# A change to a kernel

A Trainium2 kernel in raw Bass. Each change is traced through the code before it is run; then its result is given, and at the end why.

## The inputs

From the reference program:

~~~python
D_MODEL = 1024
BATCH = 1
SEQ = 512
DEPTH = 2
DEC_BATCH = 8
DEC_SEQ = 1
PAST_LEN = 4096
PAGE_SIZE = 128
N_AB = (DEPTH + 1) // 2
N_C = DEPTH // 2
EPS = 1e-6
D_A = D_MODEL // 2
CONV_W = 31
H_B = 4
D_BV = D_MODEL // 2
D_BK = D_BV // 2
DK_B = D_BK // H_B
DV_B = D_BV // H_B
GATE_RANK = 16
GATE_TAU = 16.0
GLA_CHUNK = 64
D_IN_AB = 2 * D_A + 2 * D_BK + 2 * D_BV + GATE_RANK
H_C = 16
D_NOPE = 64
D_ROPE = 32
D_V = 64
R_Q = 384
R_KV = 256
D_IN_C = R_Q + R_KV + D_ROPE
ROPE_BASE = 10000.0
MLA_SCALE = (D_NOPE + D_ROPE) ** -0.5
Q_BLOCK = 128
H_P = 8
N_KEYS = 128
N_EXPERTS = N_KEYS * N_KEYS
D_KEY = 256
D_HALF = D_KEY // 2
TOPK = 16
PEER_BLOCK = 128
kernel_name = 'hybrid_conv_gla_mla_peer_step'
~~~

The reference program's inputs, by name, type and shape:

~~~text
x_prompt: float32 [1, 512, 1024]
x_sample: float32 [8, 1, 1024]
cache_ckv: float32 [1, 320, 128, 256]
cache_kpe: float32 [1, 320, 128, 32]
state_conv: float32 [1, 8, 30, 512]
state_gla: float32 [1, 8, 4, 64, 128]
page_table: int32 [8, 32]
ab_norm: float32 [1, 1024]
ab_w_in: float32 [1, 1024, 2576]
conv_w: float32 [1, 31, 512]
conv_b: float32 [1, 512]
conv_ln_g: float32 [1, 512]
conv_ln_b: float32 [1, 512]
gla_w_gate: float32 [1, 16, 256]
gla_b_gate: float32 [1, 256]
gla_head_g: float32 [1, 128]
ab_w_out: float32 [1, 1024, 1024]
c_norm: float32 [1, 1024]
c_w_in: float32 [1, 1024, 672]
c_q_norm: float32 [1, 384]
c_kv_norm: float32 [1, 256]
c_w_q_b: float32 [1, 384, 1536]
c_w_uk: float32 [1, 256, 16, 64]
c_w_uv: float32 [1, 256, 16, 64]
c_w_out: float32 [1, 1024, 1024]
ffn_norm: float32 [2, 1024]
peer_w_q: float32 [2, 1024, 2048]
peer_keys: float32 [2, 8, 2, 128, 128]
peer_u: float32 [2, 16384, 1024]
peer_v: float32 [2, 16384, 1024]
final_norm: float32 [1024]
~~~

## The kernel

This version passes the check below. Parts that the changes do not touch are left out, as marked.

~~~python
from contextlib import ExitStack
import itertools
import numpy as np
import concourse.bass as bass
from concourse import mybir
F32 = mybir.dt.float32
I32 = mybir.dt.int32
U32 = mybir.dt.uint32
ALU = mybir.AluOpType
ACT = mybir.ActivationFunctionType
AX = mybir.AxisListType
D_MODEL, SEQ, DEC_BATCH, PAST_LEN, PAGE = 1024, 512, 8, 4096, 128
EPS = 1e-6
D_A, CONV_W, H_B, D_BV, D_BK, DK_B, DV_B, GATE_RANK = 512, 31, 4, 512, 256, 64, 128, 16
GATE_TAU = 16.0
D_IN_AB = 2 * D_A + 2 * D_BK + 2 * D_BV + GATE_RANK
H_C, D_NOPE, D_ROPE, D_V, R_Q, R_KV = 16, 64, 32, 64, 384, 256
# ... lines 18 to 20 left out
H_P, N_KEYS, D_KEY, D_HALF, TOPK = 8, 128, 256, 128, 16
N_EXPERTS = N_KEYS * N_KEYS
KC = D_MODEL // 128
# ... lines 24 to 33 left out
def bc(ap, shape):
    return ap.to_broadcast(shape)
# ... lines 36 to 40 left out
    def sem(name):
        made.append(nc.alloc_semaphore(prefix + name))
        return made[-1]
# ... lines 44 to 46 left out
K_AT, Q_AT, V_AT = 2 * D_A + D_BK, 2 * D_A, 2 * D_A + 2 * D_BK
PADDED = SEQ + 32
def even_layer(nc, w, out, ident, x_sb):
    with ExitStack() as ctx:
        def sb(name, shape, dt=F32):
            return ctx.enter_context(nc.sbuf_tensor("a_" + name, shape, dt))
        sem = signals(nc, ctx, "a_")
        w_in = sb("w_in", [128, KC, D_IN_AB])
        w_out = w_in[:, :, 0:D_MODEL]
# ... lines 56 to 67 left out
        def state(c, g, rows=slice(0, 128)):
# ... lines 69 to 85 left out
        own_row = sb("own_row", [128, DEC_BATCH])
# ... lines 87 to 119 left out
        ps = [ctx.enter_context(nc.psum_tensor(f"a_ps{i}", [128, 1024], F32)) for i in range(4)]
        half = TOK // 2
# ... lines 122 to 157 left out
        N_SMALL = 6
# ... lines 159 to 563 left out
        def _(pe):
# ... lines 565 to 629 left out
            def sample_rows():
                pe.wait_ge(gate_act, 4)
                for k in range(KC):
                    for j in range(4):
                        src = w_in[:, k, V_AT:V_AT + D_MODEL].rearrange("p (a j v) -> p j a v", a=2, j=4)[:, j]
                        last = nc.tensor.matmul(ps[3][32 * j:32 * j + 32, 0:256], xT[:, k, SEQ:PADDED], src, start=(k == 0), stop=(k == KC - 1))
                last.then_inc(smp_rows_ps, 1)
            def level(l):
# ... lines 638 to 643 left out
                for cp in range(2):
# ... lines 645 to 647 left out
                    for c in (2 * cp, 2 * cp + 1):
                        for h in range(H_B):
                            rows = slice(64 * (h % 2), 64 * (h % 2) + 64)
# ... lines 651 to 653 left out
            def turn_keys():
# ... lines 655 to 660 left out
                for h in range(H_B):
                    rows = slice(64 * (h % 2), 64 * (h % 2) + 64)
# ... lines 663 to 673 left out
            def outputs(t):
# ... lines 675 to 678 left out
                for h in range(H_B):
                    rows = slice(64 * (h % 2), 64 * (h % 2) + 64)
# ... lines 681 to 702 left out
            def sample_outer(g):
# ... lines 704 to 709 left out
                for b in range(2):
                    for h in (2 * g, 2 * g + 1):
                        at, rows = slice(32 * h, 32 * h + DEC_BATCH), slice(64 * (h % 2), 64 * (h % 2) + 64)
# ... lines 713 to 715 left out
            def sample_read():
                pe.wait_ge(skv_used, 2)
                pe.wait_ge(q_own_ready, 2)
                for b in range(DEC_BATCH):
                    for h in range(H_B):
                        rows = slice(64 * (h % 2), 64 * (h % 2) + 64)
# ... lines 722 to 830 left out
RING = 8
GROUP = 2
# ... lines 833 to 840 left out
def peer_layer(nc, w, layer, ident, x_sb, out=None):
    with ExitStack() as ctx:
        def sb(name, shape, dt=F32):
            return ctx.enter_context(nc.sbuf_tensor(f"p{layer}_{name}", shape, dt))
        def psum(name, shape):
            return ctx.enter_context(nc.psum_tensor(f"p{layer}_{name}", shape, F32))
        sem = signals(nc, ctx, f"p{layer}_")
        rows = sb("rows", [128, RING, 2 * D_MODEL])
        w_q = sb("w_q", [128, H_P, KC, D_KEY])
        keysT = sb("keysT", [128, 2 * H_P * N_KEYS])
        gain = sb("gain", [128, D_MODEL])
        eps = sb("eps", [128, 1])
        iota16 = sb("iota16", [128, TOPK])
        spread = sb("spread", [DEC_BATCH, 128])
        own_row = sb("own_row", [128, DEC_BATCH])
        low_half = sb("low_half", [128, 2])
# ... lines 857 to 897 left out
        turn = psum("turn", [128, D_MODEL])
        q_bank = psum("q_bank", [128, 512])
        s_bank = psum("s_bank", [128, 512])
# ... lines 901 to 916 left out
        SMP_SLOT = TOPK * SMP_AT
# ... lines 918 to 925 left out
        def _(sp):
# ... lines 927 to 935 left out
            if out:
# ... lines 937 to 939 left out
                for e, t in enumerate(END_ORDER):
                    sp.wait_ge(y_ready, e + 1)
                    dst = out["y_prompt"][0, 128 * t:128 * t + 128, :] if t < NT else out["y_sample"][:, 0, :]
# ... lines 943 to 945 left out
        def _(pool):
# ... lines 947 to 950 left out
            def gather(slot, at):
                if slot >= RING:
                    pool.wait_ge(rows_used, slot - RING + 1)
                nc.gpsimd.indirect_dma_start(out=rows[:, slot % RING, :], out_offset=None, in_=w[f"peer_uv{layer}"],
                                             in_offset=bass.IndirectOffsetOnAxis(ap=at, axis=0)).then_inc(rows_in[slot % RING], 16)
# ... lines 956 to 969 left out
        def _(act):
# ... lines 971 to 986 left out
            def smp_xT_out():
                act.wait_ge(smp_xT_ps, 1)
                act.wait_ge(zeroed, 2)
                src = turn[:, :].rearrange("p (k n) -> p k n", k=KC)[:, :, 0:DEC_BATCH]
# ... lines 991 to 1109 left out
        def _(dve):
# ... lines 1111 to 1240 left out
            def sample_slots():
                for g in range(H_P // GROUP):
                    slot = SMP_SLOT + GROUP * g
# ... lines 1244 to 1263 left out
            for n in range(NW):
# ... lines 1265 to 1270 left out
                for g in range(GROUPS):
                    slot = first_slot(n) + GROUP * g
# ... lines 1273 to 1313 left out
        def _(pe):
# ... lines 1315 to 1393 left out
            for n in range(NW):
# ... lines 1395 to 1401 left out
                for g in range(GROUPS):
# ... lines 1403 to 1415 left out
                    if g == 4 and n in (SMP_FIRST, SMP_SECOND):
                        transpose_q(smp_query_no(n - SMP_FIRST))
# ... lines 1418 to 1429 stand in the diff
            return ctx.enter_context(nc.sbuf_tensor("c_" + name, shape, dt))
        sem = signals(nc, ctx, "c_")
        N_IN = KC * D_IN_C
        NU = H_C * NT
        arena = sb("arena", [128, N_IN + 4 * D_MODEL])
# ... lines 1435 to 1437 left out
        w_out = arena[:, 0:KC * D_MODEL].rearrange("p (k n) -> p k n", k=KC)
# ... lines 1439 to 1442 left out
        past, carved = smp["past"], itertools.accumulate((0, H_C * SEQ, 3 * H_C * 128, 2 * NT * SEQ, NT * H_C * D_V, 4 * SEQ, 3 * SEQ, 3 * SEQ))
        kT_at, wqx_at, pT_at0, v_at, sm_at, qT_at, cqT_at, carved_end = carved
        kT = past[:, kT_at:wqx_at].rearrange("p (h n) -> p h n", h=H_C)
        w_qx = past[:, wqx_at:pT_at0].rearrange("p (k n) -> p k n", k=3)
        v = past[:, v_at:sm_at].rearrange("p (t n) -> p t n", t=NT)
        sm = past[:, sm_at:qT_at].rearrange("p (b n) -> p b n", b=4)
# ... lines 1449 to 1458 stand in the diff
        cos2 = sb("cos2", [128, NT + 1, D_ROPE])
        sin2 = sb("sin2", [128, NT + 1, D_ROPE])
        turn_q = sb("turn_q", [128, 2, SEQ])
        mask = sb("mask", [128, SEQ])
# ... lines 1463 to 1466 left out
        ckvT = latent[:, 0:2 * SEQ].rearrange("p (c n) -> p c n", c=2)
        cq = latent[:, 2 * SEQ:2 * SEQ + 2 * R_Q].rearrange("p (b n) -> p b n", b=2)
# ... lines 1469 to 1474 stand in the diff
        rot = sb("rot", [128, 2, D_ROPE])
        rot_q = sb("rot_q", [128, 2, 4, D_ROPE])
        cqT_smp = sb("cqT_smp", [128, 3, 32])
        junk = past[:, sm_at:qT_at]
        low = sb("low", [128, 4])
        sums = sb("sums", [128, 4])
        ps = [ctx.enter_context(nc.psum_tensor(f"c_ps{i}", [128, 1024], F32)) for i in range(4)]
# ... lines 1482 to 1484 left out
        small_in, norm_in, table_in, table_ready, ids_ps, ids_ready, wqx_in, wuk_in, wuv_in, wout_in = sem("small_in"), sem("norm_in"), sem("table_in"), sem("table_ready"), sem("ids_ps"), sem("ids_ready"), sem("wqx_in"), sem("wuk_in"), sem("wuv_in"), sem("wout_in")
# ... lines 1486 to 1491 left out
        s_ps, max_ready, e_ready, sum_inv, p_ready, pT_ps, pT_ready, pv_ps, o_used, y_ps, y_used = (sem(n) for n in (
            "s_ps", "max_ready", "e_ready", "sum_inv", "p_ready", "pT_ps", "pT_ready", "pv_ps", "o_used", "y_ps", "y_used"))
# ... lines 1494 to 1500 stand in the diff
            return ps[0] if t % 2 == 0 else ps[2]
        def k_at(g):
            return ps[3] if g % 2 == 0 else ps[2]
        @block.sync
        def _(sp):
# ... lines 1506 to 1517 stand in the diff
            sp.dma_start(w_qx, w["w_qx"].rearrange("(k p) n -> p k n", p=128)).then_inc(wqx_in, 16)
            for t in range(NT + 1):
# ... lines 1520 to 1528 left out
            sp.dma_start(w_out, w["c_w_out"][0].rearrange("(k p) n -> p k n", p=128)).then_inc(wout_in, 16)
            sp.wait_ge(stores[0], 32 * (NT // 2 + 1))
            sp.wait_ge(stores[1], 32 * (NT // 2))
        @block.gpsimd
        def _(pool):
# ... lines 1534 to 1540 stand in the diff
            pool.wait_ge(pT_ps, NU)
            pool.wait_ge(pv_ps, H_C // 2)
            for b in range(PAST_BUFS):
                gather_past(nc, w, smp, b)
        @block.scalar
        def _(act):
            def mean_square(t):
# ... lines 1548 to 1551 left out
                nc.scalar.activation(xs[0:n, t % 2, :], x_sb[0:n, t, :], ACT.Square, scale=D_MODEL ** -0.5, accum_out=rstd[0:n, t % 2:t % 2 + 1]).then_inc(sq_ready, 1)
                act.wait_ge(sq_ready, t + 1)
                nc.scalar.activation(rstd[0:n, t % 2:t % 2 + 1], rstd[0:n, t % 2:t % 2 + 1], ACT.Sqrt, bias=eps[0:n, :]).then_inc(root_ready, 1)
            def latent_squares(t):
# ... lines 1556 to 1560 left out
                nc.scalar.activation(junk[0:n, 512:512 + R_KV], z_at(t)[0:n, 512:512 + R_KV], ACT.Square, scale=R_KV ** -0.5, accum_out=rstd2[0:n, t % 2, 1:2]).then_inc(zsq_ready, 1)
                act.wait_ge(zsq_ready, t + 1)
                nc.scalar.activation(rstd2[0:n, t % 2, :], rstd2[0:n, t % 2, :], ACT.Sqrt, bias=eps[0:n, :]).then_inc(zroot_ready, 1)
            def latent_out(t):
                act.wait_ge(latT_ps, t + 1)
                lat, rope = ps[1][:, 512:768].rearrange("p (c n) -> p c n", c=2), ps[1][:, 768:896]
                if t == NT:
                    nc.scalar.copy(smp["ckvT"][:], lat[:, :, 0:DEC_BATCH])
                    nc.scalar.copy(smp["kpeT"][:], rope[0:32, 0:DEC_BATCH]).then_inc(rope_copied, 2)
# ... lines 1570 to 1625 left out
        def _(dve):
# ... lines 1627 to 1655 left out
            def cq_out(t):
                n = rows_of(t)
                dve.wait_ge(latT_ps, t + 1)
                dst = cqT[:, :, cols_of(t)] if t < NT else cqT_smp[:, :, 0:n]
# ... lines 1660 to 1663 left out
            def sample_rope():
# ... lines 1665 to 1667 left out
                nc.vector.tensor_tensor(rot_q[:, 0], qs[:, :, 64:96], bc(cos2[:, NT, :].unsqueeze(1), [128, 4, D_ROPE]), ALU.mult).then_inc(qp_step, 1)
                nc.vector.tensor_tensor(rot_q[:, 1], qs[:, :, 96:128], bc(sin2[:, NT, :].unsqueeze(1), [128, 4, D_ROPE]), ALU.mult).then_inc(qp_step, 1)
                dve.wait_ge(qp_step, 2)
                nc.vector.tensor_tensor(smp["qp4"][:], bc(rot_q[:, 0].unsqueeze(2), [128, 4, 4, D_ROPE]), bc(rot_q[:, 1].unsqueeze(2), [128, 4, 4, D_ROPE]), ALU.add).then_inc(qp_step, 1)
            def q_out(h):
# ... lines 1673 to 1675 left out
                nc.vector.tensor_tensor(qT[:, h % 3, :], ps[1][:, 0:512], turn_q[:, h % 2, :], ALU.mult).then_inc(q_ready, 1)
            def masked_max(i):
# ... lines 1678 to 1681 left out
                nc.vector.tensor_tensor_reduce(sm[:, i % 4, 0:keys], s_at[i % 4][:, 0:keys], mask[:, SEQ - keys:SEQ], -MLA_SCALE, 3.0e38,
                                               ALU.add, ALU.min, low[:, i % 4:i % 4 + 1]).then_inc(max_ready, 1)
# ... lines 1684 to 1687 left out
                dve.wait_ge(sum_inv, i + 1)
                nc.vector.tensor_scalar(sm[:, i % 4, 0:keys], sm[:, i % 4, 0:keys], sums[:, i % 4:i % 4 + 1], None, ALU.mult).then_inc(p_ready, 1)
            def o_out(a):
# ... lines 1691 to 1700 stand in the diff
            turn_in(1)
            dve.wait_ge(small_in, 16 * N_SMALL)
            dve.wait_ge(consts, 3)
# ... lines 1704 to 1742 left out
        def _(pe):
# ... lines 1744 to 1795 left out
            def sample_queries():
# ... lines 1797 to 1799 left out
                for part in range(2):
                    for k in range(3):
                        for j in range(4):
                            dst = qs_at[32 * j:32 * j + 32].rearrange("p (i o n) -> p i o n", i=4, o=2)[:, :, part ^ (j % 2)]
                            src = w_qx[:, k].rearrange("p (i j o n) -> p j i o n", i=4, j=4, o=2)[:, j, :, part]
# ... lines 1805 to 1835 left out
            def weighted(a):
# ... lines 1837 to 1841 left out
                for b in range(NT):
                    for odd in range(2):
                        h, at = 2 * a + odd, (P_STRIDE + 128) * b
                        last = nc.tensor.matmul(o_at[64 * odd:64 * odd + 64, 128 * b:SEQ], v[:, b, 64 * h:64 * h + 64], p_at[h % 3][:, at:at + SEQ - 128 * b],
# ... lines 1846 to 1854 stand in the diff
            turn_rows(2)
            turn_latents(0)
# ... lines 1857 to 1890 left out
            for t in range(NT):
# ... lines 1892 to 1895 left out
                for b in range(2):
                    for k in range(KC):
                        if b == 0 and t == 0 and k == KC - 1:
                            pe.wait_ge(o_used, H_C // 2)
                        last = nc.tensor.matmul(ps[t % 2][:, 512 * b:512 * b + 512], oT[:, k, cols_of(t)], w_out[:, k, 512 * b:512 * b + 512], start=(k == 0), stop=(k == KC - 1))
                last.then_inc(y_ps, 1)
def latent_sample(nc, w, ident, x_sb, smp):
    B, NQ = DEC_BATCH, 4
    BUFS, KEYS_8, PIECES = PAST_BUFS, PAST_PIECE, PAST_PIECES
# ... lines 1905 to 1911 stand in the diff
            return ctx.enter_context(nc.sbuf_tensor("d_" + name, shape, dt))
        sem = signals(nc, ctx, "d_")
# ... lines 1914 to 1936 stand in the diff
        self_pT = sb("self_pT", [128, M])
        m1 = sb("m1", [128, 2])
        mx = sb("mx", [1, M])
        nmx = sb("nmx", [1, 4, M])
        nbias = sb("nbias", [128, 1])
        sums = sb("sums", [128, 2])
# ... lines 1943 to 1948 left out
        turn = [ctx.enter_context(nc.psum_tensor(f"d_turn{i}", [128, 1024], F32)) for i in range(2)]
        s_bank = ctx.enter_context(nc.psum_tensor("d_s", [128, 2 * KEYS], F32))
        m_bank = ctx.enter_context(nc.psum_tensor("d_m", [128, 512], F32))
# ... lines 1952 to 1954 left out
        def group(j):
            return slice(M * j, M * j + M)
# ... lines 1957 to 1959 left out
        qnT_ps, qnT_ready, ql_ps, ql_ready, qp_ps, qp_ready, self_ps, self_ready = (sem(n) for n in (
            "qnT_ps", "qnT_ready", "ql_ps", "ql_ready", "qp_ps", "qp_ready", "self_ps", "self_ready"))
        turn_ps, turn_act, turn_dve, s_ps = sem("turn_ps"), sem("turn_act"), sem("turn_dve"), sem("s_ps")
        max_ready, m1_ready, m1T_ps, mx_ready, nmx_ready, bias_ps, bias_ready, e_ready, self_e_ready = (sem(n) for n in (
            "max_ready", "m1_ready", "m1T_ps", "mx_ready", "nmx_ready", "bias_ps", "bias_ready", "e_ready", "self_e_ready"))
        self_turn_ps, self_pT_ready, total_ps, total_ready, inv_ready, o_ps, o_used, fold_ps, olT_ready = (sem(n) for n in (
# ... lines 1966 to 1984 stand in the diff
            sp.dma_start(fold[:], w["fold"]).then_inc(fold_in, 16)
            sp.dma_start(fold_h[:], w["fold_h"]).then_inc(fold_in, 16)
            sp.wait_ge(ql_ps, 1)
            sp.dma_start(w_uv, w["c_w_uv"][0].rearrange("(k p) h n -> p k (h n)", p=128)).then_inc(uv_in, 16)
            sp.wait_ge(o_ps, B - 2)
            sp.dma_start(w_out, w["c_w_out"][0].rearrange("(k p) n -> p k n", p=128)).then_inc(wout_in, 16)
        @block.gpsimd
        def _(pool):
# ... lines 1993 to 1995 left out
            for b in range(BUFS, B):
                pool.wait_ge(o_ps, b - BUFS + 1)
                gather_past(nc, w, smp, b)
        @block.scalar
        def _(act):
            act.wait_ge(qnT_ps, 1)
            for odd in range(2):
                rows = slice(64 * odd, 64 * odd + 64)
                nc.scalar.copy(qnT[rows].rearrange("p (i j) b -> p i j b", j=2),
                               turn[1][rows, 512:1024].rearrange("p (i j o n) -> p o i j n", i=4, j=2, o=2)[:, odd, :, :, 0:B]).then_inc(qnT_ready, 1)
            def latent_queries_out():
                act.wait_ge(ql_ps, 1)
                for twin in range(2):
                    for odd in range(2):
                        nc.scalar.copy(qlT[:, :, :, H_C * twin:H_C * twin + H_C].rearrange("p c b (a o) -> p o c a b", o=2)[:, odd],
                                       s_bank[:, 512 * odd:512 * odd + 128].rearrange("p (c a b) -> p c a b", c=2, a=8)).then_inc(ql_ready, 1)
# ... lines 2012 to 2016 left out
            def exps(b):
# ... lines 2018 to 2024 left out
                nc.scalar.activation(sc[:], s_bank[:, :], ACT.Exp, bias=nbias[:], scale=MLA_SCALE, accum_out=sums[:, 0:1]).then_inc(e_ready, 1)
                nc.scalar.activation(self_e[:, 0:B], self_s[:, b, :], ACT.Exp, bias=nbias[:], scale=MLA_SCALE, accum_out=sums[:, 1:2]).then_inc(self_e_ready, 1)
            def weights_out(b):
                for half in range(2):
                    act.wait_ge(turn_ps, turn_count(*weights_use(b), half))
                    nc.scalar.copy(pT[:, NQ * half:NQ * half + NQ, :].rearrange("p g n -> p (g n)"), bank(1, half)).then_inc(turn_act, 1)
                act.wait_ge(self_turn_ps, b + 1)
                nc.scalar.copy(self_pT[:], self_turned[:, 0:M]).then_inc(self_pT_ready, 1)
# ... lines 2033 to 2048 left out
            for j in range(4):
                nc.scalar.copy(y_row[:, 256 * j:256 * j + 256], turn[0][32 * j:32 * j + B, 0:256]).then_inc(y_rows, 1)
        @block.vector
        def _(dve):
            dve.wait_ge(qp_ps, 1)
            src = turn[1][:, 0:512].rearrange("p (h n) -> p n h", h=H_C)[:, 0:B]
# ... lines 2055 to 2070 stand in the diff
                    nc.vector.tensor_copy(buf(g)[:, half, :], bank(0, half)).then_inc(turn_dve, 1)
            def partial_max(b):
                dve.wait_ge(s_ps, 2 * (b + 1))
                nc.vector.tensor_reduce(m1[:, 0:1], s_bank[:, :], AX.X, ALU.max).then_inc(max_ready, 1)
# ... lines 2075 to 2078 left out
            def largest(b):
# ... lines 2080 to 2084 left out
                nc.vector.tensor_scalar(nmx[:], bc(mx[:].unsqueeze(1), [1, 4, M]), -MLA_SCALE, None, ALU.mult).then_inc(nmx_ready, 1)
            def normed(b):
                dve.wait_ge(total_ps, b + 1)
                nc.vector.tensor_reduce(total[:], total_cols, AX.X, ALU.add).then_inc(total_ready, 1)
# ... lines 2089 to 2093 left out
                    dve.wait_ge(fold_ps, b)
                nc.vector.tensor_scalar(o_n[:], o_bank[:, 0:R_KV], inv[:], None, ALU.mult).then_inc(o_used, 1)
            def folded(b):
# ... lines 2097 to 2103 stand in the diff
                if b:
                    largest(b - 1)
                page_out(b, 3)
# ... lines 2107 to 2117 left out
            for n in range(2):
                dve.wait_ge(y_rows, 2 * n + 2)
                at = slice(512 * n, 512 * n + 512)
                nc.vector.tensor_tensor(x_sb[0:B, NT, at], x_sb[0:B, NT, at], y_row[:, at], ALU.add).then_inc(y_used, 1)
        @block.tensor
        def _(pe):
# ... lines 2124 to 2129 left out
            def latent_queries():
                pe.wait_ge(uk_in, 16)
                for h in range(H_C):
                    rows = slice(64 * (h % 2), 64 * (h % 2) + 64)
# ... lines 2134 to 2137 left out
            def self_scores():
                pe.wait_ge(ql_ready, 4)
                for b in range(B):
                    dst = m_bank[0:M, b:b + 1]
                    for c in range(2):
                        nc.tensor.matmul(dst, qlT[:, c, b, :], smp["ckvT"][:, c, b:b + 1], start=(c == 0), stop=False)
                    last = nc.tensor.matmul(dst, qp_self[:, b, :], smp["kpeT"][:, b:b + 1], start=False, stop=True)
# ... lines 2145 to 2183 stand in the diff
                if b:
                    pe.wait_ge(olT_ready, b)
                nc.tensor.transpose(m1_row, m1[:, 1:2], ident[:]).then_inc(m1T_ps, 1)
# ... lines 2187 to 2191 left out
            def turn_weights(b):
                pe.wait_ge(e_ready, b + 1)
                for half in range(2):
# ... lines 2195 to 2197 left out
                    last.then_inc(turn_ps, 1)
# ... lines 2199 to 2201 left out
                nc.tensor.transpose(self_turned, self_e[:], ident[:]).then_inc(self_turn_ps, 1)
            def total_sums(b):
# ... lines 2204 to 2206 left out
                nc.tensor.matmul(total_cols, fold[:], sums[:], start=True, stop=True).then_inc(total_ps, 1)
            def weighted(b):
# ... lines 2209 to 2212 left out
                for q in range(G):
                    for j in range(4):
                        slot = NQ * (4 * (q // 4) + j) + q % 4
                        nc.tensor.matmul(o_bank[group(j), 0:R_KV], pT[:, q, group(j)], latent(b, slot), start=(q == 0), stop=(q == G - 1 and j > 0))
                nc.tensor.matmul(o_bank[group(0), 0:R_KV], self_pT[:], smp_rows(b), start=False, stop=True).then_inc(o_ps, 1)
            def smp_rows(b):
                return smp["ckv"][:]
            def fold_heads(b):
                pe.wait_ge(o_used, b + 1)
                if b:
                    pe.wait_ge(olT_ready, b)
                for c in range(2):
# ... lines 2225 to 2231 stand in the diff
                turn_pages(b, 0)
                if b == 0:
                    latent_queries()
# ... lines 2235 to 2268 left out
            for h in range(H_C):
                rows = slice(64 * (h % 2), 64 * (h % 2) + 64)
# ... lines 2271 to 2275 left out
            for k in range(KC):
                for j in range(4):
                    last = nc.tensor.matmul(turn[0][32 * j:32 * j + B, 0:256], oT[:, k, :], w_out[:, k, 256 * j:256 * j + 256], start=(k == 0), stop=(k == KC - 1))
# ... lines 2279 to 2290 stand in the diff
    p = np.arange(128)
    masks = np.zeros((128, LEVELS + 1, 128), np.int32)
    for l in range(LEVELS):
# ... lines 2294 to 2299 left out
    inv = np.power(np.float32(ROPE_BASE), -np.arange(D_ROPE // 2, dtype=np.float32) / np.float32(D_ROPE // 2)).astype(np.float32)
    ang = (pos[:, :, None] * inv).astype(np.float32)
    cos, sin = np.cos(ang).astype(np.float32), np.sin(ang).astype(np.float32)
    c = np.ascontiguousarray(np.concatenate([cos, cos], axis=2)[:, 0:NT].transpose(2, 1, 0)).reshape(D_ROPE, SEQ)
    s = np.ascontiguousarray(np.concatenate([-sin, sin], axis=2)[:, 0:NT].transpose(2, 1, 0)).reshape(D_ROPE, SEQ)
    one = np.ones((D_ROPE, SEQ), np.float32)
# ... lines 2306 to 2312 stand in the diff
            "own_row32": (p[:, None] % 32 == np.arange(DEC_BATCH)[None, :]).astype(np.float32),
            "own_col32": np.tile(np.eye(DEC_BATCH, 32, dtype=np.float32)[None], (128, 1, 1)),
            "iota16": np.tile(np.arange(TOPK, dtype=np.float32), (128, 1)),
            "spread": (p[None, :] // TOPK == np.arange(DEC_BATCH)[:, None]).astype(np.float32),
# ... lines 2317 to 2323 stand in the diff
    def query_columns():
        q = a["c_w_q_b"][0].reshape(R_Q, H_C // 2, 2, D_NOPE + D_ROPE)
        nope, pe = q[..., :D_NOPE], q[..., D_NOPE:]
        turned = np.concatenate([pe[..., 16:], pe[..., :16]], axis=-1)
        even, odd = np.concatenate([nope, pe, turned], axis=-1)[:, :, 0], np.concatenate([pe, turned, nope], axis=-1)[:, :, 1]
        return np.ascontiguousarray(np.stack([even, odd], axis=2)).reshape(R_Q, H_C * 128)
    def low_rows(g):
        rows = np.zeros((4, 32, D_BK), g.dtype)
        rows[:, 32 - GATE_RANK:] = g
        return rows.reshape(128, D_BK)
    return {
# ... lines 2335 to 2338 left out
        "chan_cols": lambda: np.ascontiguousarray(np.stack([cols(a[n][0]) for n in ("conv_b", "conv_ln_g", "conv_ln_b")], axis=1)),
        "gate_b_cols": lambda: cols(a["gla_b_gate"][0]),
        "c_norm_cols": lambda: cols(a["c_norm"][0]),
        "q_norm_cols": lambda: cols(a["c_q_norm"][0]),
        "w_ukT": lambda: np.ascontiguousarray(a["c_w_uk"][0].reshape(R_KV, H_C // 2, 128).transpose(2, 1, 0)),
        "w_q_heads": lambda: np.ascontiguousarray(a["peer_w_q"].reshape(2, KC, 128, H_P, D_KEY).transpose(0, 2, 3, 1, 4)),
# ... lines 2345 to 2351 stand in the diff
def program(nc, w, out):
    with ExitStack() as ctx:
        ident = ctx.enter_context(nc.sbuf_tensor("ident", [128, 128], F32))
        x_sb = ctx.enter_context(nc.sbuf_tensor("x_sb", [128, NT + 1, D_MODEL], F32))
        even_layer(nc, w, out, ident, x_sb)
        peer_layer(nc, w, 0, ident, x_sb)
        with ExitStack() as odd:
            smp = sample_buffers(nc, odd)
# ... lines 2360 to 2366 stand in the diff
         "new_conv_prompt": (1, 1, PAD, D_A), "new_conv_sample": (1, DEC_BATCH, PAD, D_A),
         "new_gla_prompt": (1, 1, H_B, DK_B, DV_B), "new_gla_sample": (1, DEC_BATCH, H_B, DK_B, DV_B)}
# ... lines 2369 to 2373 left out
    arrays.update((k, a) for k, a in constants().items() if k in _USED)
    arrays.update((k, f()) for k, f in laid_out({n: np.asarray(a) for n, a in inputs.items()}).items() if k in _USED)
# ... lines 2376 to 2381 left out
~~~

## The check

Each version is built for the chip and then run in the instruction-level simulator with its race detector on. The run must end, and the outputs must be finite and agree with the reference within bounds. A version can fail by a data race, a semaphore race, a deadlock, NaN or inf, wrong values, a read of memory that it has not written, or a refusal by the build. The simulator fills memory that was never written with NaN and refuses most reads of bytes that still belong to an earlier tile. The race detector takes semaphore waits and drains, with what follows from them, as order. Queue order serves between TensorE's matmuls and transposes, except in the row-tile case below; on another engine it does not order a compute instruction's write after an earlier compute instruction's read, whatever the distance. It also counts as data races, when nothing orders them, two engines on one PSUM bank and 32-partition quadrant, reads included; two matmuls from different row tiles of one tiling mode into one bank and quadrant; and two Pool instructions in which different Q7 cores both read or both write the same 16 partitions, the cores being counted from each operand's start partition. A wait on an engine's compute instruction covers its earlier compute instructions. Most reads of SBUF or PSUM bytes last written under another tensor's name are refused, padding included.

## Change 1, to the kernel above

~~~diff
--- before.py
+++ after.py
@@ -1418,12 +1418,17 @@
                     if g == 6 and n == SMP_SECOND:
                         smp_scores()
 def gather_past(nc, w, smp, b):
-    at = smp["past"][:].rearrange("p (b g r) -> p b g r", b=PAST_BUFS, g=PAST_PIECES)[:, b % PAST_BUFS]
+    at = smp["past"][:].rearrange("p (b n) -> p b n", b=PAST_BUFS)[:, b % PAST_BUFS]
     for g in range(PAST_PIECES):
         piece = PAST_PIECES * b + g
-        nc.gpsimd.indirect_dma_start(out=at[:, g, :], out_offset=None, in_=w["cache_rows"],
+        nc.gpsimd.indirect_dma_start(out=at[:, LATENT * g:LATENT * g + LATENT], out_offset=None, in_=w["cache_rows"],
                                      in_offset=bass.IndirectOffsetOnAxis(ap=smp["row_ids"][:, piece:piece + 1], axis=0)
                                      ).then_inc(smp["past_in"][b % PAST_BUFS][g], 16)
+    for i in range(PAST_PIECE):
+        col, to = DEC_BATCH * PAST_PIECES + PAST_PIECE * b + i, LATENT * PAST_PIECES + 128 * i
+        nc.gpsimd.indirect_dma_start(out=at[:, to:to + 128], out_offset=None, in_=w["cache_kpeT"],
+                                     in_offset=bass.IndirectOffsetOnAxis(ap=smp["row_ids"][:, col:col + 1], axis=0)
+                                     ).then_inc(smp["rope_in"][b % PAST_BUFS], 16)
 def latent_projections(nc, w, out, ident, x_sb, smp):
     with ExitStack() as ctx:
         def sb(name, shape, dt=F32):
@@ -1449,10 +1454,10 @@
         qT = past[:, qT_at:cqT_at].rearrange("p (b n) -> p b n", b=3)
         cqT = past[:, cqT_at:carved_end].rearrange("p (c n) -> p c n", c=3)
         NB = DEC_BATCH * PAST_PIECES
-        table = sb("table", [PAST_PIECE, NB], I32)
-        table_f = sb("table_f", [PAST_PIECE, NB])
-        spread = sb("spread", [PAST_PIECE, 128])
-        part = sb("part", [128, 1])
+        NR = DEC_BATCH * PAST_PIECE
+        PIECE_AT = slice(32, 32 + PAST_PIECES)
+        table = sb("table", [32 + PAST_PIECES, NR], I32)
+        part = sb("part", [128, 2])
         norm_col = sb("norm_col", [128, KC])
         qn_col = sb("qn_col", [128, 3])
         kv_gain = sb("kv_gain", [128, R_KV])
@@ -1469,6 +1474,8 @@
         P_STRIDE = SEQ - 128
         P_ROWS = P_STRIDE * (NT - 1) + SEQ
         p_at = [past[:, pT_at0:pT_at0 + P_ROWS], past[:, pT_at0 + P_ROWS:pT_at0 + 2 * P_ROWS], latent[:, 0:P_ROWS]]
+        table_f = past[0:32 + PAST_PIECES, pT_at0 + 2 * P_ROWS:pT_at0 + 2 * P_ROWS + NR]
+        spread = past[0:32 + PAST_PIECES, pT_at0 + 2 * P_ROWS + NR:pT_at0 + 2 * P_ROWS + NR + 128]
         ckv = sb("ckv", [128, 2, R_KV])
         kz = sb("kz", [128, 2, 4, D_ROPE])
         kraw = sb("kraw", [128, D_ROPE])
@@ -1494,7 +1501,7 @@
         stores = [sem("stores_even"), sem("stores_odd")]
         w_in_in = [sem("w_in_first"), sem("w_in_second")]
         block = ctx.enter_context(nc.Block())
-        N_SMALL = 7
+        N_SMALL = 6
         def p_blocks(h, t):
             return p_at[h % 3].rearrange("p (m n) -> p m n", n=128)[:, t:t + 3 * t + 1:3, :]
         def z_at(t):
@@ -1506,12 +1513,13 @@
             half = KC // 2
             c_w_in = w["c_w_in"][0].rearrange("(k p) n -> p k n", p=128)
             sp.dma_start(w_in[:, 0:half], c_w_in[:, 0:half]).then_inc(w_in_in[0], 16)
-            for dst, name in ((table, "page_cols"), (spread, "spread"), (part, "sixteenth")):
-                sp.dma_start(dst[:], w[name]).then_inc(table_in, 16)
+            for dst, name in ((table[0:PAST_PIECE, 0:NB], "page_cols"), (table[PIECE_AT, :], "page_pieces"), (spread[0:PAST_PIECE, :], "spread"),
+                              (spread[PIECE_AT, :], "spread4"), (part[:], "part_rest")):
+                sp.dma_start(dst, w[name]).then_inc(table_in, 16)
             sp.dma_start(norm_col[:], w["c_norm_cols"]).then_inc(norm_in, 16)
             sp.dma_start(w_in[:, half:KC], c_w_in[:, half:KC]).then_inc(w_in_in[1], 16)
             sp.dma_start(kv_gain[:], w["c_kv_norm"].to_broadcast([128, R_KV])).then_inc(small_in, 16)
-            for dst, name in ((sin2, "sin2"), (cos2, "cos2"), (qn_col, "q_norm_cols"), (smp["four"], "four"), (mask, "causal"), (turn_q, "turn_q")):
+            for dst, name in ((sin2, "sin2"), (cos2, "cos2"), (qn_col, "q_norm_cols"), (mask, "causal"), (turn_q, "turn_q")):
                 sp.dma_start(dst[:], w[name]).then_inc(small_in, 16)
             sp.dma_start(w_uv, w["c_w_uv"][0].rearrange("(k p) h n -> p k (h n)", p=128)).then_inc(wuv_in, 16)
             sp.dma_start(w_uk, w["c_w_uk"][0].rearrange("(k p) h n -> p k (h n)", p=128)).then_inc(wuk_in, 16)
@@ -1534,7 +1542,7 @@
             nc.gpsimd.memset(eps[:], EPS).then_inc(consts, 1)
             nc.gpsimd.memset(cqT_smp[:], 0.0).then_inc(consts, 1)
             nc.gpsimd.memset(smp["ckv"][:], 0.0).then_inc(consts, 1)
-            pool.wait_ge(ids_ready, 1)
+            pool.wait_ge(ids_ready, 2)
             pool.wait_ge(qs_ps, 1)
             pool.wait_ge(q_ps, H_C)
             pool.wait_ge(s_ps, NU)
@@ -1691,10 +1699,12 @@
                 dve.wait_ge(pv_ps, a + 1)
                 nc.vector.tensor_copy(oT[:, a, :], o_at).then_inc(o_used, 1)
             scale_rows(0)
-            dve.wait_ge(table_in, 48)
-            nc.vector.tensor_copy(table_f[:], table[:]).then_inc(table_ready, 1)
+            dve.wait_ge(table_in, 80)
+            nc.vector.tensor_copy(table_f[0:PAST_PIECE, 0:NB], table[0:PAST_PIECE, 0:NB]).then_inc(table_ready, 1)
+            nc.vector.tensor_copy(table_f[PIECE_AT, :], table[PIECE_AT, :]).then_inc(table_ready, 1)
             dve.wait_ge(ids_ps, 1)
-            nc.vector.tensor_scalar(smp["row_ids"][:], ps[0][:, 0:NB], 128.0 / PAST_PIECE, part[:], ALU.mult, ALU.add).then_inc(ids_ready, 1)
+            nc.vector.tensor_scalar(smp["row_ids"][:, 0:NB], ps[0][:, 0:NB], 128.0 / PAST_PIECE, part[:, 0:1], ALU.mult, ALU.add).then_inc(ids_ready, 1)
+            nc.vector.tensor_scalar(smp["row_ids"][:, NB:NB + NR], ps[0][:, 512:512 + NR], float(D_ROPE), part[:, 1:2], ALU.mult, ALU.add).then_inc(ids_ready, 1)
             dve.wait_ge(norm_in, 16)
             turn_in(0)
             scale_rows(1)
@@ -1846,9 +1856,10 @@
                                                 start=(b == 0), stop=(b == NT - 1))
                 last.then_inc(pv_ps, 1)
             turn_rows(0)
-            pe.wait_ge(table_ready, 1)
-            nc.tensor.matmul(ps[0][:, 0:NB], spread[:], table_f[:], start=True, stop=True).then_inc(ids_ps, 1)
-            pe.wait_ge(ids_ready, 1)
+            pe.wait_ge(table_ready, 2)
+            nc.tensor.matmul(ps[0][:, 0:NB], spread[0:PAST_PIECE, :], table_f[0:PAST_PIECE, 0:NB], start=True, stop=True)
+            nc.tensor.matmul(ps[0][:, 512:512 + NR], spread[PIECE_AT, :], table_f[PIECE_AT, :], start=True, stop=True).then_inc(ids_ps, 1)
+            pe.wait_ge(ids_ready, 2)
             project(0)
             turn_rows(1)
             project(1)
@@ -1905,7 +1916,7 @@
     G = NP // NQ
     M = 2 * H_C
     KEYS = NQ * 128
-    TURNS = G + 2
+    TURNS = G + 1
     CKV_BUFS = 6
     with ExitStack() as ctx:
         def sb(name, shape, dt=F32):
@@ -1914,23 +1925,25 @@
         w_up = sb("w_up", [128, 2 * H_C * D_V])
         w_ukT = w_up[:, :].rearrange("p (h r) -> p h r", h=H_C // 2)
         w_uv = w_up[:, :].rearrange("p (c n) -> p c n", c=2)
-        four = smp["four"]
         fold = sb("fold", [128, 128])
         fold_h = sb("fold_h", [128, H_C])
         one = sb("one", [1, 1])
-        past, past_in = smp["past"][:].rearrange("p (b g r) -> p b g r", b=BUFS, g=PIECES), smp["past_in"]
+        past, past_in, rope_in = smp["past"][:].rearrange("p (b n) -> p b n", b=BUFS), smp["past_in"], smp["rope_in"]
         def latent(b, slot, c=None):
-            at, n = (R_KV * (slot % KEYS_8), R_KV) if c is None else (R_KV * (slot % KEYS_8) + 128 * c, 128)
-            return past[:, b % BUFS, slot // KEYS_8, at:at + n]
+            at, n = (R_KV * slot, R_KV) if c is None else (R_KV * slot + 128 * c, 128)
+            return past[:, b % BUFS, at:at + n]
+        def rope_keys(b, g):
+            piece, first = NQ * g // KEYS_8, NQ * g % KEYS_8
+            at = past[32 * piece:32 * piece + D_ROPE, b % BUFS, LATENT * PIECES:LATENT * PIECES + 128 * KEYS_8]
+            return at.rearrange("d (i s o) -> d s i o", i=KEYS_8, s=KEYS_8)[:, first:first + NQ]
         W_OUT_IN = (B - 3) % BUFS
-        w_out = past[:, W_OUT_IN].rearrange("p s r -> p (s r)")[:, 0:KC * D_MODEL].rearrange("p (k n) -> p k n", k=KC)
+        w_out = past[:, W_OUT_IN, 0:KC * D_MODEL].rearrange("p (k n) -> p k n", k=KC)
         qnT = sb("qnT", [128, H_C // 2, B])
         qlT = sb("qlT", [128, 2, B, M])
-        qpT = sb("qpT", [128, B, NQ, M])
+        qpT = sb("qpT", [128, B, M])
         qp_self = sb("qp_self", [32, B, M])
         self_s = sb("self_s", [128, B, B])
         ckvT = sb("ckvT", [128, CKV_BUFS, 2, KEYS])
-        kpeT = sb("kpeT", [128, G, 128])
         sc = sb("sc", [128, 2 * KEYS])
         self_e = sb("self_e", [128, 128])
         pT = sb("pT", [128, G, 128])
@@ -1966,19 +1979,20 @@
             "self_turn_ps", "self_pT_ready", "total_ps", "total_ready", "inv_ready", "o_ps", "o_used", "fold_ps", "olT_ready"))
         oT_ps, oT_ready, y_ps, y_rows, y_used = sem("oT_ps"), sem("oT_ready"), sem("y_ps"), sem("y_rows"), sem("y_used")
         block = ctx.enter_context(nc.Block())
-        KPE, PT = 0, 7
+        PT = 7
         GROUP_TURN = (1, 2, 3, 4, 5, 6, 8, 9)
+        ACT_TURNS, DVE_TURNS = 5, 4
         def turn_count(i, b, half):
-            return 2 * (TURNS * b + i + (b == 0 and i < PT)) - 1 + half
+            return 2 * (TURNS * b + i - 1 + (b == 0 and i < PT)) - 1 + half
         def turned(i, b, half=1):
-            n = TURNS // 2 * b + i // 2 + (b == 0 and i < PT) if i % 2 else TURNS // 2 * b + i // 2 + 1
+            n = ACT_TURNS * b + i // 2 + (b == 0 and i < PT) if i % 2 else DVE_TURNS * b + i // 2
             return (turn_act if i % 2 else turn_dve, 2 * n - 1 + half)
         def bank(i, half):
             return turn[i % 2][:, KEYS * half:KEYS * half + KEYS]
         def weights_use(b):
-            return (PT, b + 1) if b + 1 < B else (0, B)
+            return (PT, b + 1) if b + 1 < B else (1, B)
         def weights_turned(b):
-            return turned(PT, b + 1) if b + 1 < B else (turn_act, TURNS * B)
+            return turned(PT, b + 1) if b + 1 < B else (turn_act, 2 * ACT_TURNS * B)
         @block.sync
         def _(sp):
             sp.dma_start(w_ukT, w["w_ukT"]).then_inc(uk_in, 16)
@@ -2055,16 +2069,12 @@
             for twin in range(2):
                 at = slice(H_C * twin, H_C * twin + H_C)
                 nc.vector.tensor_copy(qp_self[:, :, at], src[0:32]).then_inc(qp_ready, 1)
-                nc.vector.tensor_tensor(qpT[:, :, :, at], bc(src.unsqueeze(2), [128, B, NQ, H_C]), bc(four[:].unsqueeze(1).unsqueeze(3), [128, B, NQ, H_C]), ALU.mult).then_inc(qp_ready, 1)
+                nc.vector.tensor_copy(qpT[:, :, at], src).then_inc(qp_ready, 1)
             def self_out():
                 dve.wait_ge(consts, 3)
                 dve.wait_ge(self_ps, 1)
                 nc.vector.tensor_copy(self_s[0:M].rearrange("p a b -> p (a b)")[:, 0:B * B:B + 1], m_bank[0:M, 0:B]).then_inc(self_ready, 1)
                 dve.wait_ge(self_ready, 1)
-            def rope_out(b):
-                for half in range(2):
-                    dve.wait_ge(turn_ps, turn_count(KPE, b, half))
-                    nc.vector.tensor_copy(kpeT[:, NQ * half:NQ * half + NQ, :].rearrange("p g n -> p (g n)"), bank(0, half)).then_inc(turn_dve, 1)
             def page_out(b, g):
                 for half in range(2):
                     dve.wait_ge(turn_ps, turn_count(GROUP_TURN[g], b, half))
@@ -2097,7 +2107,6 @@
                 dve.wait_ge(fold_ps, b + 1)
                 nc.vector.tensor_copy(olT[:, :, :, b], fold_out.rearrange("p (c h) -> p c h", c=2)).then_inc(olT_ready, 1)
             for b in range(B):
-                rope_out(b)
                 if b >= 2:
                     folded(b - 2)
                 page_out(b, 1)
@@ -2145,39 +2154,34 @@
                 last.then_inc(self_ps, 1)
             def turn_free(i, b, half):
                 before = i - 4 if b == 0 and i == PT + 2 else i - 2
-                if before >= 0:
+                if before >= 1:
                     pe.wait_ge(*turned(before, b, half))
                 elif b:
-                    pe.wait_ge(*turned(before + TURNS, b - 1, half))
-            def turn_rope(b):
-                for half in range(2):
-                    turn_free(KPE, b, half)
-                    for g in range(NQ * half, NQ * half + NQ):
-                        if g % 2 == 0:
-                            pe.wait_ge(past_in[b % BUFS][g // 2], 16 * (b // BUFS + 1))
-                        at = KEYS_8 * R_KV + 128 * (g % 2)
-                        last = nc.tensor.transpose(turn[0][:, 128 * g:128 * g + 128], past[:, b % BUFS, g // 2, at:at + 128], ident[:])
-                    last.then_inc(turn_ps, 1)
+                    pe.wait_ge(*turned(9 if i == 1 else 8, b - 1, half))
             def turn_pages(b, g):
                 i = GROUP_TURN[g]
                 for c in range(2):
                     turn_free(i, b, c)
+                    if c == 0 and NQ * g % KEYS_8 == 0:
+                        pe.wait_ge(past_in[b % BUFS][NQ * g // KEYS_8], 16 * (b // BUFS + 1))
                     for a in range(NQ):
                         last = nc.tensor.transpose(turn[i % 2][:, KEYS * c + 128 * a:KEYS * c + 128 * a + 128], latent(b, NQ * g + a, c), ident[:])
                     last.then_inc(turn_ps, 1)
             def scores(b, half):
                 for g in range(4 * half, 4 * half + 4):
                     pe.wait_ge(*turned(GROUP_TURN[g], b))
-                pe.wait_ge(*turned(KPE, b))
+                if half == 0:
+                    pe.wait_ge(rope_in[b % BUFS], 16 * KEYS_8 * (b // BUFS + 1))
                 if b:
                     pe.wait_ge(e_ready, b)
                 for c in range(2):
                     for j in range(4):
                         nc.tensor.matmul(s_bank[group(j), KEYS * half:KEYS * half + KEYS], qlT[:, c, b, :], buf(4 * half + j)[:, c, :], start=(c == 0), stop=False)
-                for a in range(NQ):
-                    for j in range(4):
-                        at = KEYS * half + 128 * a
-                        last = nc.tensor.matmul(s_bank[group(j), at:at + 128], qpT[:, b, a, :], kpeT[:, 4 * half + j, :], start=False, stop=(a == NQ - 1))
+                for j in range(4):
+                    g = 4 * half + j
+                    rows = slice(32 * (NQ * g // KEYS_8), 32 * (NQ * g // KEYS_8) + D_ROPE)
+                    last = nc.tensor.matmul(s_bank[group(j), KEYS * half:KEYS * half + KEYS].rearrange("p (s i o) -> p s i o", s=NQ, i=KEYS_8),
+                                            qpT[rows, b, :], rope_keys(b, g), start=False, stop=True)
                 last.then_inc(s_ps, 1)
             def turn_max(b):
                 pe.wait_ge(m1_ready, b + 1)
@@ -2225,7 +2229,6 @@
                     last = nc.tensor.matmul(fold_out[:, H_C * c:H_C * c + H_C], o_n[:, 128 * c:128 * c + 128], fold_h[:], start=True, stop=True)
                 last.then_inc(fold_ps, 1)
             for b in range(B):
-                turn_rope(b)
                 if b == 0:
                     pe.wait_ge(qnT_ready, 2)
                     pe.wait_ge(qp_ready, 4)
@@ -2279,12 +2282,14 @@
             last.then_inc(y_ps, 1)
 PAST_BUFS, PAST_PIECE, PAST_PIECES = 3, 8, NP // 8
 ROW = PAST_PIECE * (R_KV + D_ROPE)
+LATENT = PAST_PIECE * R_KV
 def sample_buffers(nc, ctx):
     def sb(name, shape, dt=F32):
         return ctx.enter_context(nc.sbuf_tensor("smp_" + name, shape, dt))
     sem = signals(nc, ctx, "smp_")
     return {"past": sb("past", [128, PAST_BUFS * PAST_PIECES * ROW]), "past_in": [[sem(f"past_in{b}_{g}") for g in range(PAST_PIECES)] for b in range(PAST_BUFS)],
-            "row_ids": sb("row_ids", [128, DEC_BATCH * PAST_PIECES], I32), "four": sb("four", [128, 4]),
+            "rope_in": [sem(f"rope_in{b}") for b in range(PAST_BUFS)],
+            "row_ids": sb("row_ids", [128, DEC_BATCH * (PAST_PIECES + PAST_PIECE)], I32),
             "ckv": sb("ckv", [128, R_KV]), "ckvT": sb("ckvT", [128, 2, DEC_BATCH]), "kpeT": sb("kpeT", [32, DEC_BATCH]),
             "qn2": sb("qn2", [128, 4, 2, D_NOPE]), "qp4": sb("qp4", [128, 4, 4, D_ROPE])}
 def constants():
@@ -2306,7 +2311,6 @@
     return {"cos2": np.concatenate([cos, cos], axis=2), "sin2": np.concatenate([-sin, sin], axis=2),
             "causal": np.concatenate([np.zeros((128, SEQ - 128)), np.where(p[None, :] <= p[:, None], 0.0, NEG_MASK)], axis=1).astype(np.float32),
             "turn_q": np.stack([np.concatenate([one, one, c, s]), np.concatenate([c, s, one, one])], axis=1),
-            "four": (p[:, None] // D_ROPE == np.arange(4)[None, :]).astype(np.float32),
             "ident": np.eye(128, dtype=np.float32),
             "fold": (p[:, None] % 32 == p[None, :] % 32).astype(np.float32),
             "fold_h": (p[:, None] % 32 == np.arange(H_C)[None, :]).astype(np.float32), "level_masks": masks,
@@ -2317,7 +2321,8 @@
             "spread8": (p[None, :] % DEC_BATCH == np.arange(DEC_BATCH)[:, None]).astype(np.float32),
             "own_row": (p[:, None] % DEC_BATCH == np.arange(DEC_BATCH)[None, :]).astype(np.float32),
             "low_half": np.stack([p % 32 < 16, p % 32 >= 16], axis=1).astype(np.float32),
-            "sixteenth": (p % TOPK).astype(np.float32)[:, None]}
+            "spread4": (p[None, :] // D_ROPE == np.arange(PAST_PIECES)[:, None]).astype(np.float32),
+            "part_rest": np.stack([p % TOPK, p % D_ROPE], axis=1).astype(np.float32)}
 def laid_out(a):
     def cols(v):
         return np.ascontiguousarray(v.reshape(-1, 128).T)
@@ -2345,7 +2350,9 @@
         "keysT": lambda: np.ascontiguousarray(a["peer_keys"].transpose(0, 4, 1, 2, 3)).reshape(2, N_KEYS, -1),
         "peer_uv0": lambda: np.concatenate([a["peer_u"][0], a["peer_v"][0]], axis=1),
         "peer_uv1": lambda: np.concatenate([a["peer_u"][1], a["peer_v"][1]], axis=1),
-        "cache_rows": lambda: np.concatenate([a["cache_ckv"][0].reshape(-1, 8 * R_KV), a["cache_kpe"][0].reshape(-1, 8 * D_ROPE)], axis=1),
+        "cache_rows": lambda: a["cache_ckv"][0].reshape(-1, 8 * R_KV),
+        "cache_kpeT": lambda: np.ascontiguousarray(a["cache_kpe"][0].reshape(-1, 16, 8, D_ROPE).transpose(0, 3, 2, 1)).reshape(-1, 128),
+        "page_pieces": lambda: np.ascontiguousarray(a["page_table"].reshape(DEC_BATCH, -1, 8).transpose(1, 0, 2)).reshape(-1, 8 * DEC_BATCH),
         "page_cols": lambda: np.ascontiguousarray(a["page_table"].reshape(-1, 8).T),
         "state_conv_cols": lambda: np.ascontiguousarray(a["state_conv"][0].reshape(DEC_BATCH, PAD, 4, 128).transpose(3, 2, 0, 1)),
     }
@@ -2360,7 +2367,7 @@
             latent_projections(nc, w, out, ident, x_sb, smp)
             latent_sample(nc, w, ident, x_sb, smp)
         peer_layer(nc, w, 1, ident, x_sb, out)
-_USED = ['ab_norm_cols', 'ab_w_in', 'ab_w_out', 'c_kv_norm', 'c_norm_cols', 'c_w_in', 'c_w_out', 'c_w_uk', 'c_w_uv', 'cache_rows', 'causal', 'chan_cols', 'conv_w_cols', 'cos2', 'ffn_norm', 'final_norm', 'fold', 'fold_h', 'four', 'gate_b_cols', 'gla_head_g', 'gate_rows', 'ident', 'iota16', 'keysT', 'level_masks', 'low_half', 'own_col32', 'own_row', 'own_row32', 'page_cols', 'peer_uv0', 'peer_uv1', 'q_norm_cols', 'sin2', 'sixteenth', 'spread', 'spread8', 'state_conv', 'state_conv_cols', 'state_gla', 'turn_q', 'w_q_heads', 'w_qx', 'w_ukT', 'x_prompt', 'x_sample']
+_USED = ['ab_norm_cols', 'ab_w_in', 'ab_w_out', 'c_kv_norm', 'c_norm_cols', 'c_w_in', 'c_w_out', 'c_w_uk', 'c_w_uv', 'cache_kpeT', 'cache_rows', 'causal', 'chan_cols', 'conv_w_cols', 'cos2', 'ffn_norm', 'final_norm', 'fold', 'fold_h', 'gate_b_cols', 'gla_head_g', 'gate_rows', 'ident', 'iota16', 'keysT', 'level_masks', 'low_half', 'own_col32', 'own_row', 'own_row32', 'page_cols', 'page_pieces', 'part_rest', 'peer_uv0', 'peer_uv1', 'q_norm_cols', 'sin2', 'spread', 'spread4', 'spread8', 'state_conv', 'state_conv_cols', 'state_gla', 'turn_q', 'w_q_heads', 'w_qx', 'w_ukT', 'x_prompt', 'x_sample']
 _OUTS = {"y_prompt": (1, SEQ, D_MODEL), "y_sample": (DEC_BATCH, 1, D_MODEL),
          "new_ckv_prompt": (1, 1, SEQ, R_KV), "new_kpe_prompt": (1, 1, SEQ, D_ROPE),
          "new_ckv_sample": (1, DEC_BATCH, 1, R_KV), "new_kpe_sample": (1, DEC_BATCH, 1, D_ROPE),
~~~

### Trace

1. Hunks in order.
- `gather_past`: latent gathers of `LATENT` = 2048 columns; eight new gathers of 128 columns from `cache_kpeT`, on `rope_in`.
- `table` becomes [36, 64]; `part` [128, 2]; `NR` = 64.
- `table_f` and `spread` move into `past`.
- `N_SMALL` 7 to 6; five table loads on `table_in`; `four` dropped.
- Pool waits `ids_ready` 2.
- DVE: two copies, two `tensor_scalar` reading `ps[0]`.
- PE: two matmuls into `ps[0]` columns 0 and 512.
- `TURNS` 10 to 9; `latent`, `rope_keys`, `qpT` reshaped; `kpeT` dropped.
- `turn_count`, `turned`, `weights_use`, `weights_turned` recounted.
- `rope_out`, `turn_rope` removed; `turn_free`, `turn_pages`, `scores` rewritten.
- `row_ids` widened to 96; host constants and layouts.

2. Sizes. NP = 32, G = 8, PIECES = 4, KEYS = 512, M = 32. One buffer of `past` holds 4 × 2304 = 9216 columns. Latents take 8192 and rope takes 8 × 128 = 1024, which fills the buffer exactly.

3. Does `table_f`/`spread` fit? The pT region is 2·NT·SEQ = 4096 wide. P_ROWS = 384·3 + 512 = 1664, so 3328 columns are used. The new views take 3328..3520, inside 4096 and under the name `past`. The gathers that overwrite them follow `pool.wait_ge(pT_ps, NU)`, later on PE than the id matmuls.

4. Table counts. Five DMAs give 80, matching `dve.wait_ge(table_in, 80)`. `small_in`: `kv_gain` plus five = 6. PE waits `table_ready` 2, which carries the `spread` loads through DVE. The id matmuls use rows 0:8 and rows 32:36, different row tiles, but banks 0 and 1 of `ps[0]`. `ids_ps` sits on the second, and a wait on an engine's compute instruction covers its earlier compute instructions. `pe.wait_ge(ids_ready, 2)` holds `project(0)` off both banks. The second `tensor_scalar` has a PSUM input and an SBUF pointer scalar, both from partition 0.

5. Indices. `page_pieces`[g, 8b+i] = page_table[b, 8g+i]. With `spread4`, partition p gets piece p//32, and id = 32·page + p%32. `cache_kpeT` row (page, d) has columns (s, o) with token 8o + s. The latent slot s of piece g on partition p holds page 8g + p//16, token 8(p%16) + s. So key column p = (i, o), and `rope_keys` "d s i o" matches the output order (s i o). Values agree.

6. Turn counts. Uses per trip: i = 1..9, with 7 absent at b = 0. `turn_count(1,0,0)` = 2(0+0+1)−1 = 1; i = 6 gives 11, 12; i = 8 gives 2·7−1 = 13; i = 9 gives 15, 16; `turn_count(1,1,0)` = 2·9−1 = 17. Continuous. The last weights: `turn_count(1,8,0)` = 143; uses before it are 8 + 63 = 71, so 142 increments. It agrees.

7. Copy counts. ACT at b = 0: i = 1, 3, 5, 9 give n = 1, 2, 3, 4. At b = 1, i = 1 gives 5, i = 7 gives 8, i = 9 gives 9. The total before the last weights is 39, so the end value is 80 = `2 * ACT_TURNS * B`. DVE: i = 2, 4, 6, 8 give 4b + 1..4. `turn_free(1, b)` waits turned(9, b−1), and `turn_free(2, b)` waits turned(8, b−1). Both are the previous users of those banks.

8. Waits that left with `turn_rope`. The `past_in` waits reappear in `turn_pages` at g = 0, 2, 4, 6 for pieces 0..3; odd g follows on PE. At b = 0, `turn[0]` is first written at i = 2 with no earlier user printed. `turn[1]` is guarded by `qnT_ready` 2 and `qp_ready` 4, and DVE still increments four times. Reuse of a buffer's rope region: `pool.wait_ge(o_ps, b - BUFS + 1)` comes from `weighted`, later on PE than `scores`. `rope_in` reaches 128 per fill, and the wait is the full count. For `w_out` in buffer 2, `o_ps` ≥ 6 follows the last reads of b = 5.

9. The new rope matmuls in `scores`. For half 0, g = 0..3 gives pieces 0, 0, 1, 1, so `rows` = 0:32, 0:32, 32:64, 32:64. For half 1, pieces 2, 2, 3, 3 give rows 64:96 and 96:128. Outputs are `s_bank[group(j), ...]`, bank `half`, quadrant j. Among the four, each has its own quadrant, so different row tiles never meet in one bank and quadrant.

10. Against the preceding latent matmuls: these have K = 128 (`qlT[:, c, b, :]`) and M = 32 into the same bank and quadrant j, and the rope matmul has K = 32, M = 32. No semaphore lies between them. Is this the counted race? The check counts "two matmuls from different row tiles of one tiling mode". The latent matmuls use 128 rows by 32 columns and the rope ones 32 by 32, which are different modes, so the explicit clause does not apply. The broader wording "except across row tiles" leaves some doubt. The Trainium skill, page PSUM — Partial Sum Buffer, states the measured collision for row tiles of one tiling mode and gives program order for matmuls. The printed `self_scores` has the same mode change but at row 0 only, so it settles nothing for rows 32, 64 and 96.

11. Same mode, other instructions. Rope matmuls of trip b and b+1 write bank `half`, quadrant j from the same row tile, since piece depends on g only; `e_ready` also lies between. Other 32×32 matmuls: `self_scores` writes `m_bank`, a different tensor. `latent_queries` writes `s_bank` from 64-row tiles, read by ACT and ordered through `ql_ready`; the driver lines are left out.

12. Operand legality. `qpT[rows, b, :]` and `rope_keys` start at the same partition, 32·piece. Is `qpT` written on all 128 rows? `tensor_copy(qpT[:, :, at], src)` covers both twins, and `src` carries the four copies from `qp4`. The moving pattern has partition plus three dims with steps 16, 128, 1, all within the row: 4·8·16 = 512 columns. The output is a contiguous bank seen as three dims. The Trainium skill, page TensorE, allows tile positions 0/32/64/96 for rows and columns. Accumulation: `start=(c == 0)` sets the bits over all 512 columns, the rope matmul adds and stops once.

13. Weighing. No step reached a certain fault; counts, indices and waits close. The riskiest new access is the 32-row rope matmul into a quadrant just written by a 128-row matmul. It is closed by the differing tiling mode and by `group(j)` giving each rope matmul its own quadrant. A race report there remains possible, and a build refusal of the three-dim operands or row 96 is less likely. The forecast is a pass.

Verdict before the run: it passes the check (chance of passing: 62 in 100).

### Result

The version passed the check.

## Why change 1 passed

A near version failed with a data race:

~~~text
PsumBankConflict: PSUM bank conflict (core 0): PE WRITE(c_ps0) and the earlier PE WRITE(c_ps0) both use PSUM bank 0, partitions 0-31, and nothing orders them: the earlier instruction is PE instruction #2260 and engine PE is only synchronized with PE instructions through #2251. PSUM collision: two Tensor Engine matmuls from different row tiles (stationary operands at SBUF partitions 0 and 32, tiling mode 32x128) write the same PSUM bank quadrant (partitions 0-127 and 0-127) without ordering. The PE array runs different row tiles of one tiling mode concurrently; on trn2 this is NRT error 1004 (PSUM_COLLISION) at 4 or more fp32 columns per matmul and silently wrong sums at 1-2 columns.
[cut]
~~~

From that version to this one:

~~~diff
--- before.py
+++ after.py
@@ -1705,5 +1705,5 @@
             dve.wait_ge(ids_ps, 1)
             nc.vector.tensor_scalar(smp["row_ids"][:, 0:NB], ps[0][:, 0:NB], 128.0 / PAST_PIECE, part[:, 0:1], ALU.mult, ALU.add).then_inc(ids_ready, 1)
-            nc.vector.tensor_scalar(smp["row_ids"][:, NB:NB + NR], ps[0][:, NB:NB + NR], float(D_ROPE), part[:, 1:2], ALU.mult, ALU.add).then_inc(ids_ready, 1)
+            nc.vector.tensor_scalar(smp["row_ids"][:, NB:NB + NR], ps[0][:, 512:512 + NR], float(D_ROPE), part[:, 1:2], ALU.mult, ALU.add).then_inc(ids_ready, 1)
             dve.wait_ge(norm_in, 16)
             turn_in(0)
@@ -1859,5 +1859,5 @@
             pe.wait_ge(table_ready, 2)
             nc.tensor.matmul(ps[0][:, 0:NB], spread[0:PAST_PIECE, :], table_f[0:PAST_PIECE, 0:NB], start=True, stop=True)
-            nc.tensor.matmul(ps[0][:, NB:NB + NR], spread[PIECE_AT, :], table_f[PIECE_AT, :], start=True, stop=True).then_inc(ids_ps, 1)
+            nc.tensor.matmul(ps[0][:, 512:512 + NR], spread[PIECE_AT, :], table_f[PIECE_AT, :], start=True, stop=True).then_inc(ids_ps, 1)
             pe.wait_ge(ids_ready, 2)
             project(0)
~~~

The tightest spot was the pair of id matmuls. Their stationary operands are `spread[0:PAST_PIECE, :]` at partition 0 and `spread[PIECE_AT, :]` at partition 32, both with 128 output partitions, and no wait lies between them.

The near version sent the second to `ps[0][:, NB:NB + NR]`, columns 32..96, beside the first at 0..32: both in bank 0. The message matches: two PE writes of `c_ps0`, bank 0, "SBUF partitions 0 and 32, tiling mode 32x128". The rule, in the message and in the Trainium skill, page PSUM — Partial Sum Buffer: different row tiles of one tiling mode may not write one bank and quadrant unordered, and both give error 1004 from 4 fp32 columns; these write 32 and 64.

This version writes `ps[0][:, 512:512 + NR]`; a bank holds 512 fp32 values, so columns 512..576 are bank 1. The DVE read moved with it, and `pe.wait_ge(ids_ready, 2)` keeps `project(0)` behind both reads.

The rope matmuls in `scores` also use several row tiles, but `group(j)` gives each its own quadrant, and the 128-row latent matmuls before them are another tiling mode. The simulator accepted that pairing; on the chip it is not run.

The trace in hindsight. Step 4 decided it: "different row tiles, but banks 0 and 1 of `ps[0]`" is the line the near version lacked. Step 13 nevertheless ranked the rope matmul as riskiest, not this pair.

The result settles, for the simulator and build only, the doubt of step 10 about 128-row followed by 32-row matmuls in one quadrant, and the doubt of step 13 about three-dim operands and row 96. Steps 2 and 3 took NP = 32 and NT = 4 from left-out lines. Steps 7, 8 and 11 rested partly on ACT and PE driver lines that are left out, and step 12 on the unprinted writer of `turn[1][:, 0:512]`.

To carry over. When a change adds a matmul whose operands start at another 32-partition row tile, compute the PSUM bank (column // 512 for fp32) and quadrants of its output and of each unordered matmul of the same tiling mode; disjoint columns inside one bank do not separate them.
